# A change to a kernel

A Trainium2 kernel in Tile. Each change is traced through the code before it is run; then its result is given, and at the end why.

## The inputs

From the reference program:

~~~python
D_MODEL = 1024
BATCH = 1
SEQ = 256
DEPTH = 2
D_MIX = D_MODEL
D_FF = 2816
NORM_EPS = 1e-6
CONV_W = 4
A_WIDTH = 384
A_HEADS = 6
A_HEAD_DIM = A_WIDTH // A_HEADS
LRU_C = 8.0
B_WIDTH = 384
B_HEADS = 6
B_HEAD_DIM = B_WIDTH // B_HEADS
B_GROUPS = 2
B_STATE = 128
B_CHUNK = 128
B_CONV_DIM = B_WIDTH + 2 * B_GROUPS * B_STATE
B_IN = B_WIDTH + B_CONV_DIM + B_HEADS
C_WIDTH = 256
C_GROUPS = 4
C_GROUP_DIM = C_WIDTH // C_GROUPS
C_CHUNK = 128
IN_COLS = 2 * A_WIDTH + B_IN + 2 * C_WIDTH
DEPTH_2 = 1
SSM_WIDTH = D_MODEL // 2
SSM_GROUP = 16
SSM_GROUPS = SSM_WIDTH // SSM_GROUP
SSM_STATE = 64
DT_MIN = 1e-3
DT_MAX = 1e-1
CONV_CH = D_MODEL // 2
CONV_K = 3
HEAD_DIM = 64
N_HEADS = (D_MODEL // 2) // HEAD_DIM
N_KV_HEADS = 2
GQA = N_HEADS // N_KV_HEADS
ATTN_WIDTH = N_HEADS * HEAD_DIM
KV_WIDTH = N_KV_HEADS * HEAD_DIM
CMP_BLOCK = 32
SEL_BLOCK = 64
N_SELECT = 16
WINDOW = 512
CMP_HIDDEN = 256
Q_CHUNK = 64
FORCE_SCORE = 1e4
NSA_BRANCHES = 3
MIX_BRANCHES = 3
RMS_EPS = 1e-6
def setup_inputs(seed=0):
    out = dict(first_inputs(seed))
    for name, value in second_inputs(seed + 1).items():
        if name != "x":
            out[name + "_2"] = value
    return out
def setup_inputs(seed=0):
    import zlib
    import numpy as np
    out = dict(_drawn_inputs(seed))
    spreads = {}
    factors = {'lru_b_r': 26.412,
     'lru_b_i': 8.0,
     'sgu_ln_g': 3.511,
     'sgu_ln_b': 8.0,
     'mix_norm_g_2': 5.507,
     'ssm_lam_re_2': 200.0,
     'q_norm_g_2': 64.0,
     'k_norm_g_2': 64.0,
     'cmp_pe_2': 49.232,
     'ffn_norm_g_2': 45.578,
     'ssm_lam_im_2': 64.0,
     'ssm_b_re_2': 64.0,
     'ssm_b_im_2': 64.0,
     'ssm_c_re_2': 64.0,
     'ssm_c_im_2': 64.0,
     'ssm_d_2': 4.507,
     'ssm_log_dt_2': 64.0,
     'ssm_w_glu_2': 3.823,
     'cmp_w1_2': 4.454,
     'cmp_w2_2': 4.01}
    for name, (base, spread) in spreads.items():
        noise = np.random.default_rng([zlib.crc32(name.encode()), seed]).standard_normal(out[name].shape)
        drawn = base * np.exp(spread * noise) if base else spread * noise
        out[name] = jnp.asarray(drawn.astype(out[name].dtype))
    for name, factor in factors.items():
        out[name] = (out[name] * factor).astype(out[name].dtype)
    return out
~~~

## The kernel

This version passes the check below. Parts that the changes do not touch are left out, as marked.

~~~python
import numpy as np
from contextlib import ExitStack
import concourse.bacc as bacc
import concourse.bass as bass
import concourse.tile as tile
from concourse import mybir as _mybir
from concourse.bass_utils import run_bass_kernel_spmd
F32 = _mybir.dt.float32
F32R = _mybir.dt.float32r
BF16 = _mybir.dt.bfloat16
I32 = _mybir.dt.int32
AF = _mybir.ActivationFunctionType
# ... lines 13 to 15 left out
S = 256
# ... lines 17 to 24 left out
class Feeder:
# ... lines 26 to 29 left out
        self.raw, self.hl = {}, {}
# ... lines 31 to 42 left out
        t = self.pool.tile([128, 2048], F32, tag="raw", bufs=self.RAW, name="raw")
# ... lines 44 to 46 left out
        self.raw[self.loaded] = v
        self.loaded += 1
    def _split(self, low=True):
        nc = self.nc
        i, (a0, a1, c0, c1) = self.units[self.split]
        raw = self.raw[i][:, a0:a1, c0:c1]
# ... lines 53 to 59 left out
        self.owed.append((l, raw, h, i, end))
# ... lines 61 to 64 left out
        for l, raw, h, i, end in self.owed:
# ... lines 66 to 91 left out
def chunk(w, k0, nk, *ranges, ua=None, uc=None):
    parts, at = [], 0
    for c0, n in ranges:
        parts.append((at, cols(w, k0, nk, c0, n)))
# ... lines 96 to 99 left out
def ffn_specs(w_gu, w_down, cuts=(4, 4)):
    out = [chunk(w_gu, sum(cuts[:i]), n, (0, 256), (FF, 256), ua=2) for i, n in enumerate(cuts)]
    for j in range(256, FF, 256):
        out.append(chunk(w_gu, 0, KT, (j, 256), uc=128))
        out.append(chunk(w_gu, 0, KT, (FF + j, 256), uc=128))
    for half in range(2):
        for k in range(0, FT, 4):
            out.append(chunk(w_down, k, min(4, FT - k), (half * 512, 512), ua=2))
    return out
class Net:
# ... lines 110 to 112 left out
        self.wp = ctx.enter_context(tc.tile_pool(name="weights", bufs=1))
        self.act = ctx.enter_context(tc.tile_pool(name="act", bufs=1))
        self.tiny = ctx.enter_context(tc.tile_pool(name="tiny", bufs=2))
        self.ps = ctx.enter_context(tc.tile_pool(name="ps", bufs=1, space=bass.MemoryType.PSUM))
    def mm(self, name="mm"):
        return self.ps.tile([128, 512], F32, tag="mm", bufs=4, name=name)
    def tr(self, name="tr"):
        return self.ps.tile([128, 512], F32, tag="tr", bufs=3, name=name)
    def mm3(self, ps, a, b, start, stop):
        mm = self.nc.tensor.matmul
        mm(ps, a[0], b[0], start=start, stop=False)
        mm(ps, a[0], b[1], start=False, stop=False)
        mm(ps, a[1], b[0], start=False, stop=stop)
    def fm(self, ps, x, w=None, c0=0):
# ... lines 127 to 131 left out
    def fm_sum(self, out):
        nc = self.nc
        wh, wl = self.feed.get()
        nk = wh.shape[1]
        p = self.mm()
        for k in range(nk):
            if k == 0:
                nc.tensor.matmul(p, wh[:, k, :], self.xx[:, k, :], start=True, stop=False)
            nc.tensor.matmul(p[:, :S], wl[:, k, :], self.xh[:, k, :], start=False, stop=False)
            if k:
                nc.tensor.matmul(p, wh[:, k, :], self.xx[:, k, :], start=False, stop=k == nk - 1)
        nc.scalar.activation(out, p[:, S:], AF.Copy)
        nc.vector.tensor_tensor(out, p[:, :S], out, op=OP.add)
# ... lines 145 to 156 left out
    def tm(self, ps, x, nk, last=0, between=None, steps=()):
# ... lines 158 to 192 left out
        def T(k):
            k = "rs_%s%s" % (k, shape[1:])
            return self.tiny.tile(shape, F32, tag=k, name=k)
# ... lines 196 to 219 left out
        raw = self.act.tile([16, 128], F32, name="g1raw")
# ... lines 221 to 231 left out
        ps = self.tr()
# ... lines 233 to 237 left out
    def col_params(self, name, rows, head=None):
        nc = self.nc
        raw = self.act.tile([128, D], F32, tag="junk", bufs=1, name="prow")[:, :128]
        nc.vector.memset(raw, 0.0)
        at, where = 0, {}
# ... lines 243 to 252 left out
        yield
        ps = self.tr()
# ... lines 255 to 257 left out
        yield t, where
    def turn(self, t):
        self.turned = []
        for k0 in (0, 4):
# ... lines 262 to 265 left out
            self.turned.append(ps)
# ... lines 267 to 270 left out
        at = [(self.turned[k // 4][:, k % 4 * 128:k % 4 * 128 + 128], k) for k in ks]
# ... lines 272 to 276 left out
    def enter(self, next_g):
        nc, feed = self.nc, self.feed
        x = (self.xh, self.xl)
        ps = [self.mm() for _ in range(2)]
# ... lines 281 to 285 left out
        if self.first:
# ... lines 287 to 293 left out
            for i in range(4):
                if i:
                    us.append(feed.take(1)[0])
# ... lines 297 to 332 left out
        ps = self.tr()
# ... lines 334 to 337 left out
    def times_r(self, out, ps, n=2):
        self.nc.vector.tensor_tensor(out.rearrange("p (a t) -> p a t", a=n), ps.rearrange("p (a t) -> p a t", a=n),
                                     self.rb[:, None, :].to_broadcast([128, n, S]), op=OP.mult)
# ... lines 341 to 395 left out
        ps = [self.mm() for _ in range(2)]
# ... lines 397 to 402 left out
        ps = [self.mm() for _ in range(2)]
# ... lines 404 to 407 left out
        ps = [[self.mm() for _ in range(2)] for _ in range(2)]
# ... lines 409 to 442 left out
    def ffn(self, next_g, post, scale, during=None):
        nc, tc = self.nc, self.tc
        with tc.tile_pool(name="hid", bufs=1) as hp:
# ... lines 446 to 449 left out
            def T(name):
                return hp.tile([128, 512], F32, tag=name, bufs=2, name=name)
# ... lines 452 to 459 left out
            for j in range(2, FT, 2):
                sg, hf = T("sg"), T("hf")
                for p in (sg, hf):
                    for o in range(2):
                        self.fm_sum(p[:, o * S:(o + 1) * S])
# ... lines 465 to 468 left out
                    if p is (hf if j == 2 else sg):
                        self.times_r(sg, sg)
# ... lines 471 to 484 left out
    def s5_params(self, p, pool, dram):
# ... lines 486 to 507 left out
        def T(shape, name, bufs=1):
            return sp_.tile(shape, F32, tag=name, bufs=bufs, name=name)
        raw = [T([128, 16, 16], "braw%d" % e) for e in range(2)]
# ... lines 511 to 522 left out
        for _ in range(4):
            yield
        cols_, at = next(gen)
# ... lines 526 to 531 left out
        yield
        V.tensor_tensor(mag, lre, dt, op=OP.mult)
        self.exp(mag, mag)
        yield
# ... lines 536 to 550 left out
        yield
# ... lines 552 to 564 left out
        yield
# ... lines 566 to 583 left out
        yield
# ... lines 585 to 592 left out
        for i in range(3):
            kl.append(power(kl[-1], "k"))
            lam.append(power(lam[-1], "l"))
# ... lines 596 to 606 left out
        yield
        db = [dram.tile([128, 4, 2, 4, 128], F32, name=k) for k in ("dram_b", "dram_c")]
        db.append(dram.tile([128, 4, 4, 128], F32, name="dram_d"))
# ... lines 610 to 623 left out
        for q in range(5):
            if q < 4:
                times(V, ts[2], ts[3], bw[q % 2], raw, kl[q], False)
            if not q:
                yield
            else:
# ... lines 630 to 655 left out
                if q < 4:
                    yield
            if q < 4:
                times(G, ts[0], ts[1], cw[1 + q % 2], cc, lam[q], True)
                G.dma_start(db[1][:, q].rearrange("p e J n -> p (e J n)"), flat(cw[1 + q % 2]))
                yield
# ... lines 662 to 674 left out
    def s5(self, p, uT, sp):
# ... lines 676 to 682 left out
        yield
        def t4(name, bufs=1):
# ... lines 685 to 703 left out
            t1, t2, t3, t4_ = t4("t1"), t4("t2"), t4("t3"), t4("t4")
            G.tensor_tensor(t3, bi, c, op=OP.mult)
            G.tensor_tensor(t4_, br, s, op=OP.mult)
            V.tensor_tensor(t1, br, c, op=OP.mult)
            V.tensor_tensor(t2, bi, s, op=OP.mult)
            V.tensor_tensor(t1, t1, t2, op=OP.add)
            V.tensor_tensor(t3, t3, t4_, op=OP.subtract)
            for g in (t1, t3):
                for jj in range(4):
                    m = p["m4"][:, 4 * J + jj:4 * J + jj + 1].to_broadcast([128, 64])
                    V.tensor_tensor_scan(g[:, jj, :], m, g[:, jj, :], 0.0, op0=OP.mult, op1=OP.add)
            gr, gi = t1, t3
            hr, hi, t5, t6 = t4("hr", 2), t4("hi", 2), t4("t2"), t4("t4")
            G.tensor_tensor(hi, gr, s, op=OP.mult)
            G.tensor_tensor(t6, gi, c, op=OP.mult)
            V.tensor_tensor(hr, gr, c, op=OP.mult)
            V.tensor_tensor(t5, gi, s, op=OP.mult)
            V.tensor_tensor(hr, hr, t5, op=OP.subtract)
            V.tensor_tensor(hi, hi, t6, op=OP.add)
            return hr, hi
        def outputs(J, h):
            ps = self.tr()
            for lag in range(4):
                PE.matmul(ps[:, lag * 64:256], dT[:, lag, J, :], uT[:, J, 0:4 - lag, :].rearrange("p i k -> p (i k)"),
                          start=lag == 0, stop=False)
            for i in range(4):
                for jj in range(4):
                    sl = slice(32 * jj, 32 * jj + 32)
                    for e in range(2):
                        PE.matmul(ps[sl, i * 64 + 1:i * 64 + 64], cT[:, i, e, J, sl], h[e][:, jj, :63],
                                  start=False, stop=i == 3 and e == 1, tile_position=(0, 32 * jj))
            A.activation(uT[:, J].rearrange("p i k -> p (i k)"), ps[:, :S], AF.Copy)
        um = [masked(0)]
        yield
        h = {}
        for J in range(6):
            if J > 1:
                outputs(J - 2, h.pop(J - 2))
            if J < 4:
                h[J] = states(J)
            yield
    def heads(self, p, d, pool):
        nc = self.nc
        V, A, PE = nc.vector, nc.scalar, nc.tensor
        def T(shape, name, bufs=1):
            return pool.tile(shape, F32, tag=name, bufs=bufs, name=name)
        kz = [[q[:, 512:].rearrange("p (h t) -> p h t", h=2) for q in d["qq"]],
              [T([128, 2, S], "kT%d" % i) for i in range(2)]]
        for k in kz:
            for half in range(2):
                nc.gpsimd.memset(k[half], 0.0)
        ss = T([128, 2, 12], "ss")
        def squares(key, at):
            junk = self.act.tile([128, D], F32, tag="junk", bufs=1, name="junk")
            for t in range(2):
                n = d[key][t].shape[-1]
                sq = junk[:, t * 512:t * 512 + n]
                A.activation(sq, d[key][t], AF.Square)
                V.tensor_reduce(ss[:, t, at:at + n // 64], sq.rearrange("p (h d) -> p h d", d=64), axis=AX.X, op=OP.add)
        squares("q", 0)
        yield
        squares("ks", 8)
        squares("kw", 10)
        d["g"] = g = T([128, 2, 24], "g")
        for t in range(2):
            A.activation(g[:, t, :], d["gates"][t], AF.Tanh, scale=0.5)
        r, _ = self.rsqrt(ss, 1.0 / 64)
        V.tensor_scalar(g, g, 0.5, 0.5, op0=OP.mult, op1=OP.add)
        gq = T([128, 1], "gq")
        V.tensor_scalar(gq, p["q_norm"][:, 0:1], 0.125, None, op0=OP.mult)
        for t in range(2):
            q3 = d["q"][t].rearrange("p (h d) -> p h d", d=64)
            V.tensor_tensor(q3, q3, r[:, t, 0:8, None].to_broadcast([128, 8, 64]), op=OP.mult)
        kn = {}
        for i, kk in enumerate(("ks", "kw")):
            for t in range(2):
                kn[i, t] = T([128, 2, 2, 64], "kn", 2)
                k3 = d[kk][t].rearrange("p (h d) -> p h d", d=64)
                for dup in range(2):
                    V.tensor_tensor(kn[i, t][:, :, dup, :], k3,
# ... lines 784 to 789 stand in the diff
                    ps = self.tr()
                    for j in range(4):
                        PE.transpose(ps[:, j * 128:(j + 1) * 128], d["q"][t][:, j * 128:(j + 1) * 128], self.ident)
                    A.activation(qT[:, :, t * 128:(t + 1) * 128], ps.rearrange("p (j t) -> p j t", j=4), AF.Copy,
                                 scale=gq)
            ps = self.tr()
            for t in range(2):
                for h in range(2):
                    c = h * 256 + t * 128
                    PE.transpose(ps[:, c:c + 128], kn[i, t][:, h].rearrange("p a d -> p (a d)"), self.ident)
            for half in range(2):
                sl = slice(half * 64, half * 64 + 64)
                A.activation(kz[i][half][sl].rearrange("p h t -> p (h t)"), ps[sl], AF.Copy,
                             scale=p["k_norm"][sl, i + 1:i + 2])
            d["kT", i] = kz[i]
        yield
    def compressed(self, p, d, T, tr32):
        nc = self.nc
        V, G, A, PE = nc.vector, nc.gpsimd, nc.scalar, nc.tensor
        w2 = T([128, 2, 2, 64], "w2")
        G.dma_start(w2, self.io["cmp_w2_2"][0].rearrange("w (m p) d -> p w m d", p=128))
        R = []
        for i in range(2):
            ps = self.tr()
            PE.matmul(ps[:, :S], self.swap, d["kv"][i], start=True, stop=True)
            rf = self.act.tile([128, D], F32, tag="junk", bufs=1, name="rf")
            rf = rf[:, :256].rearrange("p (i h c) -> p i h c", i=16, h=2)
            pe = p["pe"][:, 16 * i:16 * i + 16, None]
            for h in range(2):
                for par in range(2):
                    sl = slice(par * 64, par * 64 + 64)
                    src = d["kv"][i] if h == par else ps[:, :S]
                    V.tensor_tensor(rf[sl, :, h, :],
                                    src[sl].rearrange("p (c i b) -> p b i c", c=8, b=2)[:, par],
                                    pe[sl].to_broadcast([64, 16, 8]), op=OP.add)
            r = tr32([128, 16, 32], "r%d" % i)
            self.split(r[:, :, 0:16], r[:, :, 16:32], rf.rearrange("p i h c -> p i (h c)"))
            R.append(r)
        yield
        hid = T([128, 2, 2, 16], "hid")
        sums = []
        def hidden(i):
            ps = self.tr()
            for m in range(2):
                PE.matmul(ps[:, m * 16:(m + 1) * 16], sums[i][0:32, m * 128:(m + 1) * 128], self.both,
                          start=True, stop=True)
            V.tensor_copy(hid[:, i].rearrange("p m c -> p (m c)"), ps[:, :32])
        for i in range(2):
            for part in range(2):
                ps = self.tr()
                for k in range(8 * part, 8 * part + 8):
                    if k % 4 == 0:
                        w = self.feed.get()
                    for a in range(2):
# ... lines 844 to 856 stand in the diff
        V.tensor_tensor(h2, hc, hc, op=OP.mult)
        V.tensor_scalar(h2, h2, 0.044715, 1.0, op0=OP.mult, op1=OP.add)
        V.tensor_tensor(h2, h2, hc, op=OP.mult)
        A.activation(h2, h2, AF.Tanh, scale=float(np.sqrt(2.0 / np.pi)))
        V.scalar_tensor_tensor(h2, h2, 1.0, hc, op0=OP.add, op1=OP.mult)
        V.tensor_scalar(hc, h2, 0.5, None, op0=OP.mult)
        yield
        ps = self.tr()
        for i in range(2):
            for m in range(2):
                PE.matmul(ps[0:16, i * 64:(i + 1) * 64], hid[:, i, m, :], w2[:, i, m, :],
                          start=m == 0, stop=m == 1)
        kv = T([16, 2, 64], "ckv")
        V.tensor_copy(kv.rearrange("p a d -> p (a d)"), ps[0:16, :128])
        sk = T([16, 1], "sk")
        junk = self.act.tile([128, D], F32, tag="junk", bufs=1, name="junk")
        A.activation(junk[0:16, 0:64], kv[:, 0, :], AF.Square, accum_out=sk)
        rk, _ = self.rsqrt(sk, 1.0 / 64)
        kd = T([16, 2, 64], "kd")
        for dup in range(2):
            V.tensor_scalar(kd[:, dup, :], kv[:, 0, :], rk, None, op0=OP.mult)
# ... lines 878 to 883 stand in the diff
        for b in range(2):
            sl = slice(b * 64, b * 64 + 64)
            A.activation(kcT[sl, :, b, :], ps[sl, 0:16].rearrange("p (h c) -> p h c", h=2), AF.Copy,
                         scale=p["k_norm"][sl, 0:1])
        vb = T([64, 8, 64], "vb")
        V.tensor_tensor(vb, ps[0:64, None, 64:128].to_broadcast([64, 8, 64]),
                        self.cblk[:, :, None].to_broadcast([64, 8, 64]), op=OP.mult)
        yield
        ps = self.tr()
        for t in range(2):
            for j in range(4):
                c = t * 64 + j * 16
                PE.matmul(ps[:, c:c + 16], d["qT"][:, j, t * 128:(t + 1) * 128],
                          kcT[:, j // 2].rearrange("p b c -> p (b c)"), start=True, stop=True)
        s = T([128, 2, 8, 8], "cs")
        m, z = T([128, 2, 8], "cmx"), T([128, 2, 8], "cz")
        bc = [128, 2, 8, 8]
        for t in range(2):
            V.tensor_tensor(s[:, t], ps[:, t * 64:t * 64 + 64].rearrange("p (h c) -> p h c", h=8),
                            self.cmask[:, t, None, :].to_broadcast(bc[:1] + bc[2:]), op=OP.add)
        V.tensor_reduce(m, s, axis=AX.X, op=OP.max)
        V.tensor_scalar(m, m, -1e29, None, op0=OP.max)
        V.tensor_tensor(s, s, m[:, :, :, None].to_broadcast(bc), op=OP.subtract)
        A.activation(s, s, AF.Exp)
        V.tensor_reduce(z, s, axis=AX.X, op=OP.add)
        V.tensor_scalar(z, z, 1e-30, None, op0=OP.max)
        V.reciprocal(z, z)
        V.tensor_tensor(z, z, d["g"].rearrange("p t (h b) -> p t h b", b=3)[:, :, :, 0], op=OP.mult)
        V.tensor_tensor(s, s, z[:, :, :, None].to_broadcast(bc), op=OP.mult)
        yield
# ... lines 914 to 920 stand in the diff
            ps = self.tr()
            PE.matmul(ps, pT[:, t * 128:(t + 1) * 128], vb.rearrange("p h d -> p (h d)"), start=True, stop=True)
            V.tensor_tensor(d["o"][t], d["o"][t], ps, op=OP.add)
        yield
    def attention(self, d, T):
        nc = self.nc
        V, A, PE = nc.vector, nc.scalar, nc.tensor
        d["o"] = [self.act.tile([128, D], F32, tag="xs", bufs=2, name="o")[:, :512] for _ in range(2)]
        groups = []
        for i in range(2):
            for t in range(2):
                per = 4 // (t + 1)
                hs = [list(range(b + c, min(b + c + 2 * per, 8), 2)) for b in range(2)
                      for c in range(0, 8, 2 * per)]
                groups += [(i, t, h, n == 0, n == len(hs) - 1) for n, h in enumerate(hs)]
        def scores(i, t, hs):
            nk = t + 1
            ps = self.tr()
            for n, h in enumerate(hs):
                c = n * nk * 128
                PE.matmul(ps[:, c:c + nk * 128], d["qT"][:, h // 2, t * 128:(t + 1) * 128],
                          d["kT", i][h % 2][:, h // 4, :nk * 128], start=True, stop=False)
                PE.matmul(ps[:, c + t * 128:c + t * 128 + 128], self.identb, self.below,
                          start=False, stop=True)
            m = T([128, 4], "m", 2)
            V.tensor_reduce(m[:, :len(hs)], ps.rearrange("p (h k) -> p h k", h=len(hs)), axis=AX.X, op=OP.max,
                            negate=True)
            e = T([128, 512], "e", 2)
            z = d["z", i, t]
            for n, h in enumerate(hs):
                c = slice(n * nk * 128, (n + 1) * nk * 128)
                A.activation(e[:, c], ps[:, c], AF.Exp, bias=m[:, n:n + 1], accum_out=z[:, h:h + 1])
            return e
        def turn(e, n):
            pt = self.tr()
            for q in range(4):
                PE.transpose(pt[:, q * 128:(q + 1) * 128], e[:, q * 128:(q + 1) * 128], self.ident)
            eT = T([128, 512], "eT", 2)
            if n % 2:
                V.tensor_copy(eT, pt)
            else:
                A.activation(eT, pt, AF.Copy)
            return eT
        def values(eT, i, t, hs, first, last):
            nk = t + 1
            if first:
                d["po"] = self.ps.tile([128, 512], F32, tag="po", bufs=1, name="po")
            po = d["po"]
            for n, h in enumerate(hs):
                for k in range(nk):
                    c = (n * nk + k) * 128
                    PE.matmul(po[:, h * 64:h * 64 + 64], eT[:, c:c + 128],
                              d["vs" if i == 0 else "vw"][k][:, (h // 4) * 64:(h // 4) * 64 + 64],
                              start=k == 0, stop=k == nk - 1)
            if not last:
                return
            z = d["z", i, t]
            V.tensor_scalar(z, z, 1e-30, None, op0=OP.max)
            V.reciprocal(z, z)
            V.tensor_tensor(z, z, d["g"][:, t, :].rearrange("p (h b) -> p h b", b=3)[:, :, 1 + i], op=OP.mult)
            p3, o3 = (a.rearrange("p (h d) -> p h d", d=64) for a in (po, d["o"][t]))
            zb = z[:, :, None].to_broadcast([128, 8, 64])
            if i == 0:
                V.tensor_tensor(o3, p3, zb, op=OP.mult)
            else:
                ot = self.act.tile([128, D], F32, tag="junk", bufs=1, name="ot")[:, :512]
                V.tensor_tensor(ot.rearrange("p (h d) -> p h d", d=64), p3, zb, op=OP.mult)
                V.tensor_tensor(d["o"][t], d["o"][t], ot, op=OP.add)
        es, ets = {}, {}
        for n in range(len(groups) + 2):
            if n >= 2:
                values(ets.pop(n - 2), *groups[n - 2])
            if 1 <= n <= len(groups):
                ets[n - 1] = turn(es.pop(n - 1), n)
            if n < len(groups):
                i, t, hs, first, _ = groups[n]
                if first:
                    d["z", i, t] = T([128, 8], "z", 2)
                es[n] = scores(i, t, hs)
            yield
    def block2(self, p, next_g):
# ... lines 1002 to 1009 left out
        def fm_pair(src=None):
            ps = self.mm()
            w = feed.get() if src else None
            for o in range(2):
                self.fm(ps[:, o * S:(o + 1) * S], src or x, w, o * 128 if src else 0)
            return ps
# ... lines 1016 to 1020 left out
        with ExitStack() as ctx:
# ... lines 1022 to 1027 left out
            with ExitStack() as inner:
# ... lines 1029 to 1031 left out
                        V.tensor_tensor(uT[:, 2 * o + a].rearrange("p i k -> p k i"),
                                        r3(ps)[:, a].rearrange("p (k i) -> p k i", i=4),
                                        self.rb.rearrange("p (k i) -> p k i", i=4), op=OP.mult)
                pq = self.enter(next_g)
                next(s5)
                d["q"], d["qq"] = [], []
                for t in range(2):
                    q = self.act.tile([128, D], F32, tag="xs", bufs=2, name="q")
                    A.activation(q[:, :512], pq[t], AF.Copy, scale=self.r[:, t:t + 1])
                    d["qq"].append(q)
                    d["q"].append(q[:, :512])
                heads = self.heads(p, d, bp)
                ps = fm_pair()
                self.bcast_r()
                next(heads)
                put_u(0, ps)
                put_u(1, fm_pair())
                next(s5)
                ps = fm_pair()
                kv = bp.tile([128, 2, S], F32, name="kv")
                self.times_r(kv.rearrange("p a t -> p (a t)"), ps)
                d["kv"] = [kv[:, i, :] for i in range(2)]
                background.append(s5)
                tick()
                def keys(name, n):
                    pk = [self.mm() for _ in range(2)]
                    self.tm([q[:, :n] for q in pk], x, KT)
                    out = []
                    for t in range(2):
                        k = bp.tile([128, n], F32, name="%s%d" % (name, t))
                        A.activation(k, pk[t][:, :n], AF.Copy, scale=self.r[:, t:t + 1])
                        out.append(k)
                    return out
                ks = keys("ks", 256)
                tick()
                kw = keys("kw", 280)
                for name, k in (("s", ks), ("w", kw)):
                    d["k" + name] = [q[:, 0:128] for q in k]
                    d["v" + name] = [q[:, 128:256] for q in k]
                d["gates"] = [q[:, 256:280] for q in kw]
                tick()
                next(heads)
                background.append(heads)
                rb2 = bp.tile([128, S], F32, name="rb2")
                V.tensor_tensor(rb2, self.rb, self.rb, op=OP.mult)
                def conv_in(n):
                    cx = ring()
                    V.tensor_tensor(r3(cx), r3(fm_pair()), rb2[:, None, :].to_broadcast([128, 2, S]), op=OP.mult)
                    tick(n)
                    V.tensor_tensor(cx, cx, fm_pair(), op=OP.mult)
                    tick(n)
                    pb = fm_pair()
                    tick(n)
                    return cx, pb
                cx, pb = conv_in(1)
                for g in (s5, heads):
                    for _ in g:
                        pass
                background.clear()
            feed.help("PP-")
            np_ = pool("nsa")
            def T(shape, name, bufs=1):
                return np_.tile(shape, F32, tag=name, bufs=bufs, name=name)
            def tr32(shape, name):
                return np_.tile(shape, F32R, tag=name, bufs=1, name=name)
            conv, ysp = ([tr32([128, 4, S], k + a) for a in "hl"] for k in ("cv", "y"))
            acc = T([128, KT, S], "acc")
            def conv_out(c, cx, pb):
                cz = r3(ring())
                for o in range(2):
                    j = 2 * c + o
                    self.conv(cz[:, o, :], cx[:, o * S:(o + 1) * S],
                              lambda k: p["conv_w_2"][:, k * 4 + j:k * 4 + j + 1], None, 3)
                G.tensor_tensor(cz, cz, self.rb[:, None, :].to_broadcast([128, 2, S]), op=OP.mult)
                V.tensor_tensor(cz, cz, r3(pb), op=OP.mult)
                self.split(conv[0][:, 2 * c:2 * c + 2, :], conv[1][:, 2 * c:2 * c + 2, :], cz)
            conv_out(0, cx, pb)
            A.activation(uT, uT, AF.Gelu_apprx_tanh)
            for j in range(4):
                h, l = (a[:, j, :].rearrange("p (k i) -> p i k", i=4) for a in ysp)
# ... lines 1112 to 1124 stand in the diff
                ts, t0 = ring(), ring()
                pl, ps = fm_pair(ysp), fm_pair(ysp)
                A.activation(ts, ps, AF.Tanh, scale=0.5)
                V.scalar_tensor_tensor(t0, ts, 1.0, pl, op0=OP.add, op1=OP.mult)
# ... lines 1129 to 1135 stand in the diff
                V.scalar_tensor_tensor(pair(acc, o), pair(acc, o), 0.5, t0, op0=OP.mult, op1=OP.add)
                if o % 2:
# ... lines 1138 to 1144 stand in the diff
                if o == 1:
                    osp = [tr32([128, 4, S], "y" + a) for a in "hl"]
                    for j in range(0, 4, 2):
                        ps = self.tr()
                        for i in (j, j + 1):
                            for t in range(2):
                                c = (i - j) * 256 + t * 128
                                PE.transpose(ps[:, c:c + 128], d["o"][t][:, i * 128:(i + 1) * 128], self.ident)
                        self.split(*(q[:, j:j + 2, :].rearrange("p a t -> p (a t)") for q in osp), ps)
                    feed.help("-")
            mh, ml = self.xh, self.xl
            def residual(o, to):
                ac = pair(acc, o)
                V.tensor_tensor(ac, ac, to, op=OP.add)
                h, l = (q[:, 2 * o:2 * o + 2, :] for q in (mh, ml))
                A.activation(h, r3(ac), AF.Copy, scale=0.5)
                V.scalar_tensor_tensor(l, r3(ac), 0.5, h.bitcast(F32), op0=OP.mult, op1=OP.subtract)
            last = None
            for o in range(4):
                to = ring()
                V.scalar_tensor_tensor(to, tgs[o], 1.0, fm_pair(osp), op0=OP.add, op1=OP.mult)
                if last is not None:
                    residual(o - 1, last)
                last = to
            residual(3, last)
            def add(ps, t, half):
                cs = slice(half * 512, half * 512 + 512)
                V.tensor_tensor(self.x[t][:, cs], self.x[t][:, cs], ps, op=OP.add)
            self.out_proj((mh, ml), range(KT), add, lambda ps, t, half: None, lambda t: None)
        self.ffn(None, None, 1.0)
    def softplus(self, out, x, sign):
        nc = self.nc
        shape = list(x.shape)
        def tmp(n):
            return self.tiny.tile(shape, F32, tag="sp_%s%s" % (n, shape[1:]), bufs=1, name="sp_" + n)
        e, z, z2, q, m = (tmp(n) for n in ("e", "z", "w", "q", "m"))
        nc.scalar.activation(e, x, AF.Abs)
        nc.scalar.activation(e, e, AF.Exp, scale=-1.0)
        nc.vector.tensor_scalar(m, x, sign, 0.0, op0=OP.mult, op1=OP.max)
        nc.vector.tensor_scalar(z, e, 2.0, None, op0=OP.add)
        nc.vector.reciprocal(z, z)
        nc.vector.tensor_tensor(z, z, e, op=OP.mult)
        nc.vector.tensor_tensor(z2, z, z, op=OP.mult)
        nc.vector.tensor_scalar(q, z2, 1.0 / 17.0, None, op0=OP.mult)
        for k in (15, 13, 11, 9, 7, 5, 3):
            nc.vector.scalar_tensor_tensor(q, q, 1.0 / k, z2, op0=OP.add, op1=OP.mult)
        nc.vector.scalar_tensor_tensor(q, q, 1.0, z, op0=OP.add, op1=OP.mult)
        nc.vector.scalar_tensor_tensor(out, q, 2.0, m, op0=OP.mult, op1=OP.add)
    def exp(self, out, x):
        V = self.nc.vector
        shape = list(x.shape)
        n, r, q = (self.tiny.tile(shape, F32, tag="ex_" + k, bufs=1, name="ex_" + k) for k in "nrq")
        i = self.tiny.tile(shape, I32, tag="ex_i", bufs=1, name="ex_i")
        V.tensor_scalar(r, x, 88.0, -87.0, op0=OP.min, op1=OP.max)
        V.tensor_scalar(n, r, 1.0 / np.log(2.0), BIG, op0=OP.mult, op1=OP.add)
        V.tensor_scalar(n, n, BIG, None, op0=OP.subtract)
        V.scalar_tensor_tensor(r, n, -0.693359375, r, op0=OP.mult, op1=OP.add)
        V.scalar_tensor_tensor(r, n, 0.693359375 - np.log(2.0), r, op0=OP.mult, op1=OP.add)
        V.tensor_scalar(q, r, 1.0 / 5040, None, op0=OP.mult)
        for c in (720, 120, 24, 6, 2, 1):
            V.scalar_tensor_tensor(q, q, 1.0 / c, r, op0=OP.add, op1=OP.mult)
        V.tensor_scalar(i, n, 127.0, 2.0 ** 23, op0=OP.add, op1=OP.mult)
        V.scalar_tensor_tensor(out, q, 1.0, i.bitcast(F32), op0=OP.add, op1=OP.mult)
    def conv(self, out, ps, w, b, taps):
        nc = self.nc
        if b is None:
            nc.vector.tensor_scalar(out, ps, w(taps - 1), None, op0=OP.mult)
        else:
            nc.scalar.activation(out, ps, AF.Identity, scale=w(taps - 1), bias=b)
        for lag in range(1, taps):
            nc.vector.scalar_tensor_tensor(out[:, lag:], ps[:, :S - lag], w(taps - 1 - lag),
                                           out[:, lag:], op0=OP.mult, op1=OP.add)
    def consts(self):
        nc, c = self.nc, self.const
        self.triu = c.tile([128, 128], F32, name="triu")
        nc.gpsimd.memset(self.triu, 1.0)
        nc.gpsimd.affine_select(self.triu, self.triu, pattern=[[1, 128]], compare_op=OP.is_ge,
                                fill=0.0, base=0, channel_multiplier=-1)
        self.ones = c.tile([128, 128], F32, name="ones")
        nc.gpsimd.memset(self.ones, 1.0)
        self.identb = c.tile([128, 128], BF16, name="identb")
        nc.vector.tensor_copy(self.identb, self.ident)
        self.above = c.tile([128, 128], BF16, name="above")
        nc.gpsimd.memset(self.above, 0.0)
        nc.gpsimd.affine_select(self.above, self.above, pattern=[[1, 128]], compare_op=OP.is_ge,
                                fill=-1e30, base=0, channel_multiplier=-1)
# ... lines 1231 to 1266 left out
    def layer_params(self, p, l):
# ... lines 1268 to 1272 left out
        rows.append(("ssd_conv_w", io["ssd_conv_w"][l].rearrange("k (a p) -> (k a) p", p=128)))
        rows.append(("lru_conv_w", io["lru_conv_w"][l].rearrange("k (a p) -> (k a) p", p=128)))
        rows.append(("sgu_b_s", io["sgu_b_s"][l]))
# ... lines 1276 to 1290 left out
        for _ in range(6):
            yield
        t, at = next(gen)
# ... lines 1294 to 1300 left out
        yield
# ... lines 1302 to 1304 left out
        yield
        ps = self.tr()
# ... lines 1307 to 1312 left out
        yield
# ... lines 1314 to 1317 left out
    def _mixer(self, p, next_g, post, mp):
# ... lines 1319 to 1321 left out
        def T(shape, name, bufs=1):
            return mp.tile(shape, F32, tag=name, bufs=bufs, name=name)
        def fm_pair(n=2, between=None):
            ps = self.mm()
            for o in range(n):
                self.fm(ps[:, o * S:(o + 1) * S], x)
                if o == 0 and between is not None:
                    between()
            return ps
# ... lines 1331 to 1351 left out
        def conv_pair(c, ps):
            xr = T([128, 512], "xr", 2)
            self.times_r(xr, ps)
# ... lines 1355 to 1365 left out
        ps = fm_pair(between=self.bcast_r)
# ... lines 1367 to 1369 left out
        def sums():
# ... lines 1371 to 1386 left out
        self.tm([q[:, :390] for q in puv], x, KT, steps=(
            sums, lambda: decays(0, 0), lambda: decays(0, 3), lambda: decays(1, 0)))
# ... lines 1389 to 1400 left out
        ps = fm_pair()
# ... lines 1402 to 1409 left out
        ps = fm_pair()
# ... lines 1411 to 1436 left out
        ps = fm_pair(between=mix)
# ... lines 1438 to 1451 left out
        def inputs(t):
# ... lines 1453 to 1456 left out
            xdt.append(T([128, 6, 64], "xdt%d" % t))
            V.tensor_tensor(xdt[t], p3, dt[:, t, :, None].to_broadcast([128, 6, 64]), op=OP.mult)
            xd.append(T([128, 6, 64], "xd%d" % t))
            V.tensor_tensor(xd[t], p3, p["ssd_d"][:, :, None].to_broadcast([128, 6, 64]), op=OP.mult)
        ps = fm_pair(between=lambda: inputs(0))
# ... lines 1462 to 1474 left out
        ps = fm_pair(between=turned)
        self.times_r(flat(gg[:, 0:2, :]), ps)
        ps = fm_pair(1)
# ... lines 1478 to 1481 left out
        self.times_r(gg[:, 2, :], ps[:, :S], 1)
# ... lines 1483 to 1540 left out
def mixer_specs(w_in, w_out):
    out = [chunk(w_in, k, 4, (768, 384), (2048, 128), ua=2) for k in (0, 4)]
    out.append(chunk(w_in, 0, KT, (384, 256), uc=128))
    out += [chunk(w_in, k, 4, (2176, 390), ua=2) for k in (0, 4)]
    for ranges in ([(640, 128), (1152, 128)], [(1280, 256)], [(1536, 256)], [(1792, 256)], [(0, 256)]):
        out.append(chunk(w_in, 0, KT, *ranges, uc=128))
    out.append(chunk(w_in, 0, KT, (256, 128)))
# ... lines 1548 to 1571 left out
def kern(tc, io, out):
    with ExitStack() as ctx:
# ... lines 1574 to 1596 left out
        dram = ctx.enter_context(tc.tile_pool(name="dram", bufs=1, space=bass.MemoryType.DRAM))
        def during():
            n.consts2()
            yield
            yield from n.s5_params(p2, b2, dram)
# ... lines 1602 to 1615 left out
~~~

## The check

Each version is built for the chip and then run in the instruction-level simulator with its race detector on. The run must end, and the outputs must be finite and agree with the reference within bounds. A version can fail by a data race, a semaphore race, a deadlock, NaN or inf, wrong values, a read of memory that it has not written, or a refusal by the build. The simulator fills memory that was never written with NaN and refuses most reads of bytes that still belong to an earlier tile. Tile gives a tile its slot at its first write; tiles of one tag take their slots in the order in which the code first writes them, while other ready work may be reordered; a deadlock over slots is found when the kernel is built. The race detector takes semaphore waits and drains, with what follows from them, as order. Queue order serves between TensorE's matmuls and transposes, except in the row-tile case below; on another engine it does not order a compute instruction's write after an earlier compute instruction's read, whatever the distance. It also counts as data races, when nothing orders them, two engines on one PSUM bank and 32-partition quadrant, reads included; two matmuls from different row tiles of one tiling mode into one bank and quadrant; and two Pool instructions in which different Q7 cores both read or both write the same 16 partitions, the cores being counted from each operand's start partition. A wait on an engine's compute instruction covers its earlier compute instructions. Most reads of SBUF or PSUM bytes last written under another tensor's name are refused, padding included.

## Change 1, to the kernel above

~~~diff
--- before.py
+++ after.py
@@ -784,6 +784,7 @@
                                     r[:, t, 8 + 2 * i:10 + 2 * i, None].to_broadcast([128, 2, 64]), op=OP.mult)
             yield
             if i == 0:
+                yield
                 qT = self.act.tile([128, D], F32, tag="postg", bufs=1, name="qT")
                 d["qT"] = qT = qT.rearrange("p (j t) -> p j t", j=4)
                 for t in range(2):
@@ -844,13 +845,14 @@
                         PE.matmul(ps[0:32, 0:256], R[i][:, k, :], w[a][:, k % 4, :], start=k % 8 + a == 0,
                                   stop=k % 8 + a == 8)
                 if part == 0:
-                    if i:
-                        hidden(0)
-                    sums.append(T([128, 256], "sums"))
+                    sums.append(T([128, 256], "sums%d" % i))
                     V.tensor_copy(sums[i][0:32, :], ps[0:32, 0:256])
                 else:
                     V.tensor_tensor(sums[i][0:32, :], sums[i][0:32, :], ps[0:32, 0:256], op=OP.add)
+                    if i:
+                        hidden(0)
                 yield
+        yield
         hidden(1)
         yield
         h2, hc = T([128, 64], "h2"), hid.rearrange("p a b c -> p (a b c)")
@@ -878,6 +880,7 @@
         kcT = T([128, 2, 2, 8], "kcT")
         G.memset(kcT, 0.0)
         yield
+        yield
         ps = self.tr()
         PE.transpose(ps[:, 0:16], kd.rearrange("p a d -> p (a d)"), self.ident[0:16, 0:16])
         PE.matmul(ps[0:64, 64:128], self.csel, kv[:, 1, :], start=True, stop=True)
@@ -914,7 +917,7 @@
         ps = self.tr()
         for t in range(2):
             PE.transpose(ps[0:64, t * 128:(t + 1) * 128], s[:, t].rearrange("p h c -> p (h c)"), self.ident)
-        pT = T([128, 256], "sums")[0:64, :]
+        pT = T([128, 256], "sums0")[0:64, :]
         V.tensor_copy(pT, ps[0:64, :256])
         yield
         for t in range(2):
@@ -1112,13 +1115,15 @@
                 self.split(h, l, uT[:, j])
             background[:] = [self.attention(d, T), self.compressed(p, d, T, tr32)]
             cx, pb = conv_in(1)
-            def tanh_gate(ps):
+            def tanh_gate():
                 tg = T([128, 512], "tg", 4)
-                self.times_r(tg, ps)
+                for o in range(2):
+                    self.fm_sum(tg[:, o * S:(o + 1) * S])
+                self.times_r(tg, tg)
                 A.activation(tg, tg, AF.Tanh, scale=0.5)
                 return tg
             for o in range(4):
-                tg = tanh_gate(fm_pair())
+                tg = tanh_gate()
                 tick()
                 if o == 0:
                     conv_out(1, cx, pb)
@@ -1129,7 +1134,7 @@
                 V.scalar_tensor_tensor(pair(acc, o), tg, 1.0, t0, op0=OP.add, op1=OP.mult)
                 tick()
             for o in range(4):
-                tg = tanh_gate(fm_pair())
+                tg = tanh_gate()
                 tick()
                 t0 = ring()
                 V.scalar_tensor_tensor(t0, tg, 1.0, fm_pair(conv), op0=OP.add, op1=OP.mult)
@@ -1138,7 +1143,7 @@
                     tick()
             tgs = []
             for o in range(4):
-                tgs.append(tanh_gate(fm_pair()))
+                tgs.append(tanh_gate())
                 if o == 0:
                     while background:
                         tick()
~~~

### Trace

1. Hunks in order.
   - `heads`: one more `yield` before `qT` (act tag "postg", bufs 1).
   - `compressed`, loop: tag "sums" becomes "sums0" and "sums1"; `hidden(0)` moves from part 0 of i=1 to after part 1 of i=1; a `yield` is added before `hidden(1)`.
   - `compressed`: a second `yield` before the `kd` transpose.
   - `pT` takes tag "sums0".
   - `tanh_gate` loses its argument and calls `self.fm_sum` on two halves of `tg`, then `self.times_r(tg, tg)`; three call sites follow (PSUM tag "mm", 4 slots, and the weight feed).

2. `heads`. Does the extra step leave work unfinished? After two `next(heads)` calls the generator joins `background`, and `for g in (s5, heads): for _ in g: pass` exhausts it before `background.clear()`. `kn` has 2 slots: `kn[0,0]` and `kn[0,1]` are written before the yields, transposed after them, and the i=1 pair comes later in the same code order. `heads` takes nothing from the feed. `d["qT"]` is first read in `attention` and `compressed`, both created after the drain. The other users of "postg" are in left-out lines; slot reuse there still waits for release. Closed.

3. Feed order. Could the new yields shift which weights `compressed` takes relative to the main code? Its gets are at `if k % 4 == 0`: k=0,4 for part 0 and k=8,12 for part 1, so two per segment in segments 1 to 4 (segment 0 builds `R`). Both new yields come after segment 4. Every `tick()` in the main code stays where it was, so segments 1 to 4 run at the same places. The body of `tick` is left out, but nothing in `compressed` ahead of those gets changes in number of steps. Closed.

4. Feed count in the gate. `fm_pair()` without a source passes `w=None` and c0=0 for each of two halves, so each half has a unit of its own; the body of `fm` is left out, but c0=0 for both halves fits only separate units. `fm_sum` does one `self.feed.get()` per call, two calls per gate: the same count and order. `wh[:, k, :]` must be 128 columns wide for a 128-partition output; with c0=0 per half a unit is one 128-column block, as `uc=128` makes it in `ffn_specs`.

5. `fm_sum` arithmetic. With k=0: `start=True` over the whole 512-column bank with `xx[:, 0, :]`, then `wl` times `xh` into `p[:, :S]`. For k=4: `wl·xh` into `p[:, :256]`, then `wh·xx` into 512 columns. For k=7: the last `wh·xx` carries `stop`. The first matmul covers all columns of the bank, so every later one adds, as the Trainium skill's PSUM page says of `has_written` bits. Columns 0–255 hold wh·xh + wl·xh and 256–511 hold wh·xl: the three products of `mm3`. Is `xx` current in `block2`? Its construction is left out; `fm_sum` itself mixes `self.xx` and `self.xh` as two forms of one input. `residual` overwrites `xh` only in the last loop, after all twelve gates are traced. No stale read follows from the printed lines.

6. The gate's readers. ScalarE reads `p[:, S:]` and writes `out`; VectorE then reads `p[:, :S]` and `out`. Do two engines meet on one bank? The VectorE add reads the `out` that ScalarE writes, so the wait on that write also follows ScalarE's PSUM read. The add has one PSUM input and one SBUF input, which is legal, and writes fp32 to SBUF. Both halves of `tg` (0–255, 256–511) are written before `times_r(tg, tg)` reads 512 columns. That call is elementwise in place with one shape and offset on both sides; fp32 with two tensor inputs runs at 1× on the vector-engine page, so no second-half write overtakes a read. The tanh reads after the multiply.

7. "mm" slots. Across the first gate `pb` is live from `conv_in(1)` until `conv_out(1, cx, pb)`. The gate takes two more tiles, each freed by its own ScalarE and VectorE reads, so at most three of four are held. Then `pl` and `ps` take two after `pb` is read. In the third loop, four `tg` tiles stay live in 4 slots; earlier ones were last read by their `scalar_tensor_tensor`. No cycle.

8. `sums`. Trip (0,0): `sums0` gets partitions 0:32, 256 columns, by `tensor_copy`. (0,1): add. (1,0): `sums1` written. (1,1): add, then `hidden(0)` reads `sums[0][0:32]`, complete since (0,1). After the empty step `hidden(1)` reads `sums[1]`. Previously one slot forced `hidden(0)` before `sums[1]`; with two tags that force is not needed. `hid[:, 0]` and `hid[:, 1]` are both written before `hc` reads `hid`. Closed.

9. `pT` under "sums0". Shape [128,256], one slot: its first write `V.tensor_copy(pT, ...)` waits for release of `sums[0]`, last read by `hidden(0)` matmuls, many steps earlier. `pT` rows 0:64 are all written before the `PE.matmul(ps, pT[...])`. `sums1` adds 256·4 = 1024 bytes per partition to pool "nsa"; the total cannot be formed from the lines given.

10. "tr" slots, 3, first written in code order. Does `hidden(0)` in segment 4 block `attention`? The tight point there is the first write of `o[0]` (tag "xs", held by `q`, whose second half is the key tile). It needs the scores of groups 2–5, while `po` has one slot. The `hidden(0)` tile needs only `sums0` and a VectorE copy into `hid`, neither reading `o`, `po` or "eT", so it likely frees. The same holds for the part tile. No cycle.

11. Later alignment. `compressed` now ends two steps later, so its adds into `d["o"]` move further behind attention's first write of `o`. `while background: tick()` in the third loop still makes sure that it has ended before the `osp` transposes at o == 1. The "junk" tile of `compressed` does not depend on attention's `ot`, so that single slot cannot close a ring.

12. Forecast. No fault certain on any schedule was found. The riskiest new access is the gate's pair of readers on one bank, closed by `nc.vector.tensor_tensor(out, p[:, :S], out, op=OP.add)` depending on ScalarE's write of `out`. What remains open is the unseen SBUF margin for 1 KiB and the hidden body of `tick`. A pass is expected.

Verdict before the run: it passes the check (chance of passing: 87 in 100).

### Result

The version passed the check. It also gave the right result on a Trainium2 chip.

## Why change 1 passed

A near version deadlocked:

~~~text
DeadlockException: Deadlock detected!
Tile sums_11184 (needed by I-11185, InstTensorCopy from kernel.py::849) is waiting for a slot of tag 'sums' (without tag= or offset=, a tile's tag is its name) of pool 'nsa' (bufs=1); all of that tag's slots are held by sums_10968.
Tile raw_11204 (needed by I-11205, InstDMACopy from kernel.py::46) is waiting for a slot of tag 'raw' (without tag= or offset=, a tile's tag is its name) of pool 'weights' (bufs=3); all of that tag's slots are held by raw_11057, raw_11085, raw_11162.
[cut]
~~~

From that version to this one:

~~~diff
--- before.py
+++ after.py
@@ -846,5 +846,5 @@
                                   stop=k % 8 + a == 8)
                 if part == 0:
-                    sums.append(T([128, 256], "sums"))
+                    sums.append(T([128, 256], "sums%d" % i))
                     V.tensor_copy(sums[i][0:32, :], ps[0:32, 0:256])
                 else:
@@ -918,5 +918,5 @@
         for t in range(2):
             PE.transpose(ps[0:64, t * 128:(t + 1) * 128], s[:, t].rearrange("p h c -> p (h c)"), self.ident)
-        pT = T([128, 256], "sums")[0:64, :]
+        pT = T([128, 256], "sums0")[0:64, :]
         V.tensor_copy(pT, ps[0:64, :256])
         yield
~~~

`hidden(0)` now comes after `V.tensor_tensor(sums[i][0:32, :], ...)` of i=1, so `sums[0]` must stay live past the first write of `sums[1]`. The line that permits this is `sums.append(T([128, 256], "sums%d" % i))`: "sums0" and "sums1" have a slot each.

The near version had `T([128, 256], "sums")` with bufs=1. Its `V.tensor_copy(sums[i][0:32, :], ps[0:32, 0:256])` for i=1 needed the only slot, but the last reader of `sums[0]`, `hidden(0)`, stood later in the code, behind that write and the add on the same tile. The message names this pair: sums_11184, wanted by I-11185, an InstTensorCopy, waits while sums_10968 holds every slot. From the code these are `sums[1]` and `sums[0]`. The raw_11204 entry is likely a consequence: the feed backs up behind matmuls that cannot proceed. The message is cut, so that link is not shown.

In the kernel before the change one slot sufficed, because `if i: hidden(0)` stood ahead of the `T(...)` and its copy, so the reader came before the next writer.

The deciding rule is the stated Tile one, that a tile takes its slot at its first write and tiles of one tag take slots in code order, together with `tc.manual_schedule()`, under which an instruction that has to wait holds up everything written after it on its engine. The near version gave no program; this version also ran correctly on the chip.

The trace in hindsight. Step 8 decided it: it ran the four trips, saw that one slot "forced `hidden(0)` before `sums[1]`", and showed that two tags lift that. It did not name the outcome of a single tag, a deadlock at build. Step 10 overstates one need: the first write of `o[0]` does not need the scores of groups 2–5. It needs only one of the two "xs" slots. The first `q` tile holds the keys of the even heads, because `d["kT", i][h % 2]` picks the tile, and its last score reader is group 3, with heads 4 and 6; groups 4 and 5 read the other `q` tile. The real need is weaker than the one the step tested, and the pass bears out its finding of no cycle. The recount agrees: two gets per segment in segments 1 to 4, two `fm_sum` calls per gate, 1024 bytes for the extra tile, two added steps in `compressed`.

Steps 3, 4 and 5 leaned on the left-out bodies of `tick` and `fm` and on the construction of `xx`. The pass settles the open doubts of step 12, the 1 KiB in pool "nsa" and the step alignment, along with the currency of `xx`, for this version.

To carry over. When a read of a tile moves past the first write of the next tile of the same tag, compare the number of live tiles with that tag's bufs, and check that the last reader of the old tile does not depend on the new tile's first write, through another tag's slots or the order that `tc.manual_schedule()` fixes on an engine as well as through data: `hidden(0)` reads nothing of `sums[1]`, and the near version still deadlocked.
